# A change to a kernel

A Trainium2 kernel in raw Bass. Each change is traced through the code before it is run; then its result is given, and at the end why.

## The inputs

From the reference program:

~~~python
D_MODEL = 1024
BATCH = 1
SEQ = 512
DEPTH = 2
MIX_WIDTH = D_MODEL // 2
RET_HEADS = 4
RET_V_DIM = MIX_WIDTH // RET_HEADS
RET_QK_DIM = RET_V_DIM // 2
RET_CHUNK = 128
SC_WIDTH = MIX_WIDTH
SC_KERNEL = 3
CF_WIDTH = MIX_WIDTH
CF_KERNEL = 31
N_BRANCH = 3
D_FF = int(round(8 * D_MODEL / 3 / 256)) * 256
FFN_KERNEL = 3
ROPE_BASE = 10000.0
EPS = 1e-6
IN_SIZES = [RET_HEADS * RET_QK_DIM, RET_HEADS * RET_QK_DIM, MIX_WIDTH, MIX_WIDTH,
            SC_WIDTH, SC_WIDTH, SC_WIDTH, CF_WIDTH, CF_WIDTH, N_BRANCH * D_MODEL]
IN_WIDTH = sum(IN_SIZES)
CHUNK = 64
GM_WIDTH = 1024
GM_GROUPS = 4
GM_BLOCK = 128
MLA_HEADS = 8
MLA_NOPE = 128
MLA_ROPE = 64
MLA_VDIM = 128
MLA_QK_DIM = MLA_NOPE + MLA_ROPE
MLA_Q_RANK = 384
MLA_KV_RANK = 256
MLA_WIDTH = MLA_HEADS * MLA_VDIM
ROPE_THETA = 10000.0
Q_BLOCK = 128
LRU_WIDTH = 1280
LRU_BLOCKS = 16
LRU_BW = LRU_WIDTH // LRU_BLOCKS
LRU_C = 8.0
CONV_W = 4
N_IN = sum(IN_SIZES_2)
_drawn_inputs = setup_inputs
def setup_inputs(seed=0):
    out = dict(first_inputs(seed))
    for name, value in second_inputs(seed + 1).items():
        if name != "x":
            out[name + "_2"] = value
    return out
def setup_inputs(seed=0):
    import zlib
    import numpy as np
    out = dict(_drawn_inputs(seed))
    spreads = {}
    factors = {'cf_ln_b': 6.903,
     'pre_norm_g_2': 3.065,
     'gm_ln_g_2': 8.0,
     'gm_ln_b_2': 8.0,
     'gm_bs_2': 7.64,
     'mla_q_norm_g_2': 8.0,
     'mla_kv_norm_g_2': 8.0,
     'lru_conv_b_2': 22.772,
     'lru_b_a_2': 64.0,
     'lru_b_x_2': 64.0,
     'post_norm_g_2': 4.797}
    for name, (base, spread) in spreads.items():
        noise = np.random.default_rng([zlib.crc32(name.encode()), seed]).standard_normal(out[name].shape)
        drawn = base * np.exp(spread * noise) if base else spread * noise
        out[name] = __import__('jax').numpy.asarray(drawn.astype(out[name].dtype))
    for name, factor in factors.items():
        out[name] = (out[name] * factor).astype(out[name].dtype)
    return out
~~~

## The kernel

This version passes the check below. Parts that the changes do not touch are left out, as marked.

~~~python
from contextlib import ExitStack
import concourse.bass as bass
import numpy as np
from concourse import mybir
F32 = mybir.dt.float32
F32R = mybir.dt.float32r
ALU = mybir.AluOpType
ACT = mybir.ActivationFunctionType
AX_X = mybir.AxisListType.X
P = 128
S = 512
NT = S // P
# ... lines 13 to 19 left out
NF = 22
# ... lines 21 to 67 left out
        A, L = "w_in_2", l + 2
# ... lines 69 to 124 left out
    at, out = 0, {}
# ... lines 126 to 133 left out
NV = max(NV1, NV2)
CHUNKS = plan()
NAME = {name: c for c, (name, _) in enumerate(CHUNKS)}
WIDTH = [width(c) for c in CHUNKS]
NRAW, NSP, LA = 4, 4, 2
# ... lines 139 to 150 left out
EARLY = {0: ("0/ca0", "0/cb0", "0/ca1", "0/cb1"), 1: ("0/upg0", "0/upv0", "0/upg1", "0/upv1"),
# ... lines 152 to 162 left out
    def up(self, *events):
        self.n += self.step
        for e in events:
            Signal.value[e] = (self.sem, self.n)
        return self.sem, self.step
def at(*event):
    return Signal.value.get(event, (None, 0))
# ... lines 170 to 173 left out
    def wait_ge(self, sem, value):
        pass
# ... lines 176 to 178 left out
    def wait_ge(self, sem, value):
        assert sem is not None and value > 0, "a wait for what nothing signals"
        if self.past.get(id(sem), 0) < value:
            self.past[id(sem)] = value
            self.e.wait_ge(sem, value)
class Banks:
    def __init__(self):
        self.turn, self.held, self.tile, self.of = 0, set(), [None] * 8, {}
    def take(self, key, hold=False):
        while self.turn in self.held:
            self.turn = (self.turn + 1) % 8
        b = self.turn
        self.turn = (b + 1) % 8
        if hold:
            self.held.add(b)
        before, self.tile[b], self.of[key] = self.tile[b], key, b
        return b, before
    def let_go(self, key):
        self.held.discard(self.of[key])
    def take_from(self, key, old, hold=False):
# ... lines 199 to 201 left out
        before, self.tile[b], self.of[key] = self.tile[b], key, b
# ... lines 203 to 229 left out
    for L in (0, 1):
# ... lines 231 to 235 left out
    for L in (2, 3):
# ... lines 237 to 243 left out
ROWS_T = {B: (24, (28, 29), (30, 31), 60) for B in (0, 1, 3)}
ROWS_T.update({B: (63, (60, 61), (67, 68), 62) for B in FFN})
ROWS_T.update({B: (32, (36, 37), (38, 39), 64) for B in (5, 6)})
ROWS_AT = {"y": 0, "new0": 1, "new1": 3, "x0": 5, "x1": 7, "turn0": 7, "turn1": 8, "lo0": 9, "lo1": 10}
# ... lines 248 to 258 left out
def build(nc, x_in, wst, vec, cst, tab, gmb, gains_in, out):
    ctx = ExitStack()
    with ctx:
# ... lines 262 to 268 left out
        X = sb("X", [P, 8 * S], F32)
# ... lines 270 to 272 left out
        vt = sb("vt", [P, 2, NV], F32)
# ... lines 274 to 277 left out
        ident, ones = ct[:, 0, :], ct[:, 1, :]
# ... lines 279 to 285 left out
        def F(i, n=1):
            return view("f", F32, i * S, n * S)
# ... lines 288 to 291 left out
        def xt(t, n):
            return X[:, (2 * t + n) * S:(2 * t + n + 1) * S]
# ... lines 294 to 296 left out
        def gain(B, norm, n):
            return F(ROWS_T[B][0], 4)[:, (2 * norm + n) * S:(2 * norm + n + 1) * S]
# ... lines 299 to 306 left out
        def stat(t):
            return small(4 + t)
# ... lines 309 to 320 left out
        def vec1(L, name, n=0):
            return vt[:, L % 2, V1[name] + n:]
        def vec2(L, name, n=0):
            return vt[:, L % 2, V2[name] + n:]
        s_raw = [sem(f"s_raw{i}") for i in range(NRAW)]
        s_out = sem("s_out")
        group_done = Signal(sem("s_group_done"))
        hi_cut, lo_cut = (Signal(sem(n)) for n in ("s_hi_cut", "s_lo_cut"))
        act_tile, act_hi, act_square = (Signal(sem(n)) for n in ("s_act_tile", "s_act_hi", "s_act_square"))
        dve_tile, dve_lo, dve_tap, dve_col = (Signal(sem(n)) for n in ("s_dve_tile", "s_dve_lo", "s_dve_tap",
# ... lines 331 to 337 left out
        def landed(name):
            if name not in loads:
                loads[name] = sem(f"s_{name}")
            Signal.value[("landed", name)] = (loads[name], 16)
            return loads[name], 16
# ... lines 343 to 345 left out
        def bank(key):
            return ps[:, banks.of[key], :]
        def tensor(e, w):
            def take(key, hold=False):
                b, before = banks.take(key, hold)
                if before is not None:
                    w.wait_ge(*at("free", before))
                return ps[:, b, :]
# ... lines 354 to 357 left out
            def mm(o, a, b, start, stop):
                return e.matmul(o, a, b, start=start, stop=stop, skip_group_check=True)
# ... lines 360 to 397 left out
            def small_step(what, L=None, i=None, j=None):
                if what == "ret_turn":
# ... lines 400 to 404 left out
                    last.then_inc(*group_done.up(("done", ("rt", L, i))))
                elif what == "ln_centre":
                    o = take(("lnm", L))
                    w.wait_ge(*at("ln_sum", L))
                    mm(o, ones, F(62), True, True).then_inc(*group_done.up(("done", ("lnm", L))))
# ... lines 410 to 428 left out
            def early_second(B):
                for a in range(2):
                    for name in EARLY[B]:
# ... lines 432 to 436 left out
                        if a:
                            banks.let_go(name)
                            last.then_inc(*group_done.up(("done", name), ("closed", NAME[name])))
                banks.turn = banks.of["tr", B, 2, 0]
            def turn_rows(B, t):
                H = ROWS_T[B][2]
                for a in range(2):
                    key = ("tr", B, t, a)
                    o = take_from(key, ("y", B, t, a)) if B else take(key)
                    w.wait_ge(*at("landed", "cst"))
                    w.wait_ge(*at("h_out", B, t, a))
                    for i in range(4):
                        last = e.transpose(o[:, i * P:(i + 1) * P], F(H[a])[:, i * P:(i + 1) * P], ident)
                    last.then_inc(*group_done.up(("done", key)))
            def rows_by(B, t, n, ks, xs, h, l, cols, last_k, closes=None):
# ... lines 452 to 457 left out
                if ends:
                    last.then_inc(*group_done.up(*ends))
# ... lines 460 to 513 left out
            def gate_proj(L, b, g, p, ys, ready, first=0, kind="one"):
# ... lines 515 to 517 left out
                for j in range(8):
# ... lines 519 to 523 left out
                    if kind == "pair":
# ... lines 525 to 533 left out
                        last.then_inc(*group_done.up(("done", key), *closes))
                    else:
                        n = 8 if len(ys) == 8 else 5
                        o = None
                        for k0 in range(0, len(ys), n):
# ... lines 539 to 546 left out
                            last.then_inc(*group_done.up(("closed", NAME[name]), *ends))
            def mixer1(L):
# ... lines 549 to 556 left out
                for c in range(4):
                    slot(f"{L}/v{c}")
                    h, l = weights(f"{L}/v{c}")
                    for t in range(NT):
# ... lines 561 to 565 left out
                        if c == 3:
                            closes = (("closed", NAME[f"{L}/v3"]),) if t == NT - 1 else ()
                            last.then_inc(*group_done.up(("done", ("v", L, t)), *closes))
                        elif t == NT - 1:
                            last.then_inc(*group_done.up(("closed", NAME[f"{L}/v{c}"])))
                for h in range(4):
# ... lines 572 to 574 left out
                    for i in range(NT):
                        o = take(("qk", L, h, i))
                        mm(o[:, 0:S - P * i], F(50 + h // 2)[pr, i * P:(i + 1) * P], F(48 + h // 2)[pr, i * P:S], True,
                           True).then_inc(*group_done.up(("done", ("qk", L, h, i))))
# ... lines 579 to 586 left out
                    last.then_inc(*group_done.up(("done", ("o", L, h))))
# ... lines 588 to 603 left out
            def mixer2(L):
# ... lines 605 to 610 left out
                for p in range(2):
                    slot(f"{L}/qr{p}")
                    h, l = weights(f"{L}/qr{p}")
                    for j in range(2):
# ... lines 615 to 619 left out
                        last.then_inc(*group_done.up(("done", ("qr", L, 2 * p + j)), *closes))
                for n in range(2):
                    h, l = weights(f"{L}/vb{n}")
                    for t in range(NT):
# ... lines 624 to 630 left out
                        last.then_inc(*group_done.up(("done", ("vb", L, n, t)), *closes))
                def heads(h):
                    hi, lo = weights(f"{L}/qk{h}")
                    o = take(("qn", L, h))
                    group(o, hi, lo, [k * P for k in range(3)], qs).then_inc(*group_done.up(("done", ("qn", L, h))))
# ... lines 636 to 642 left out
                def scores(h):
# ... lines 644 to 648 left out
                    for i in range(NT):
# ... lines 650 to 654 left out
                        mm(o[:, 0:n], qr[:, b], kr_l[:, 0:n], False, True).then_inc(
                            *group_done.up(("done", ("s", L, h, i))))
                def turn(h):
                    for a, ms in enumerate(((0,), (1,), (2, 3))):
# ... lines 659 to 665 left out
                        last.then_inc(*group_done.up(("done", ("pt", L, h, a))))
                def values(h):
# ... lines 668 to 674 left out
                    last.then_inc(*group_done.up(("done", ("ob", L, h))))
                def last_gate(some):
# ... lines 677 to 681 left out
                    if some[-1] == 7:
                        last.then_inc(*group_done.up(("done", name), ("closed", NAME[name])))
# ... lines 684 to 696 left out
                for n in range(2):
                    o = [take(("va", L, n, t)) for t in range(NT)]
                    for c in range(4):
                        name = f"{L}/va{n}_{c}"
                        h, l = weights(name)
                        for t in range(NT):
# ... lines 703 to 708 left out
                            if c == 3:
                                last.then_inc(*group_done.up(("done", ("va", L, n, t)), *closes))
                            elif closes:
                                last.then_inc(*group_done.up(*closes))
# ... lines 713 to 715 left out
                for j in range(8):
# ... lines 717 to 719 left out
                    o = take(("mix", L, j))
                    w.wait_ge(*at("masked", L))
                    for b in range(NT):
                        w.wait_ge(*at("ln", L, b))
                        last = mm(o[:, b * P:(b + 1) * P], F(32 + 2 * b, 2)[:, j * P:(j + 1) * P],
                                  F(44)[:, (j // 2) * P:(j // 2 + 1) * P], True, True)
                    last.then_inc(*group_done.up(("done", ("mix", L, j))))
                gate_proj(L, "a", "a", "a", pair(16, 24, 8), ("a_lo", L))
                for hf in range(2):
                    for j in range(5 * hf, 5 * hf + 5):
                        tile(f"{L}/xc{j}", xs)
                    for j in range(5 * hf, 5 * hf + 5):
# ... lines 732 to 736 left out
                        o = take(("ra", L, j))
                        group(o, h, l, [k * P for k in range(len(ks))], xc).then_inc(
                            *group_done.up(("done", ("ra", L, j))))
                        o = take(("ri", L, j))
                        group(o, h, l, [(len(ks) + k) * P for k in range(len(ks))], xc).then_inc(
                            *group_done.up(("done", ("ri", L, j)), ("closed", NAME[f"{L}/lru{j}"])))
# ... lines 743 to 748 stand in the diff
            for L in (0, 1):
                mixer1(L)
                ffn(L)
            for L in (2, 3):
                mixer2(L)
        def scalar(e, w):
            cut_at = [0]
            def cut(upto):
                while cut_at[0] <= min(upto, len(CHUNKS) - 1):
                    c = cut_at[0]
                    cut_at[0] += 1
                    w.wait_ge(s_raw[c % NRAW], 16 * (c // NRAW + 1))
                    if c in KEPT:
                        w.wait_ge(*at(*KEPT_FROM[c]))
                    elif RING[c] >= NSP:
                        w.wait_ge(*at("closed", RING_AT[RING[c] - NSP]))
                    h, _ = split_at(c)
                    e.copy(h[:, 0:WIDTH[c]], raw[:, c % NRAW, 0:WIDTH[c]]).then_inc(*hi_cut.up(("hi", c)))
            def slot(name):
                cut(NAME[name] + LA)
                for step in BESIDE.get(NAME[name], ()):
                    small_step(*step)
            def small_step(what, L=None, i=None, j=None):
                if what == "tap" and i == 30:
                    w.wait_ge(*at("glu", L, j))
                    w.wait_ge(*at("landed", f"vec{L}"))
                    e.activation(F(20 + j), F(16 + j), ACT.Identity, bias=vec1(L, "cfb", j)[:, 0:1],
                                 scale=vec1(L, "cfw", 31 * j + 30)[:, 0:1]).then_inc(*act_tile.up(("tap", L, 30, j)))
                elif what == "ret_norm":
                    rs = small(2 + i % 2)
                    w.wait_ge(*at("r_shift", L, i))
                    for n in range(NT):
                        ts = slice(n * P, (n + 1) * P)
                        e.activation(F(40 + i)[:, ts], bank(("o", L, i))[:, ts], ACT.Identity, bias=rs[:, 4 + n:5 + n],
                                     scale=rs[:, n:n + 1]).then_inc(*act_tile.up(("r_norm", L, i, n), ("free", ("o", L, i))))
# ... lines 784 to 799 left out
                elif what == "n_squares":
                    tiles, acc, tmp = ((47, 48, 49), 61, (62, 63)) if i == "q" else ((50, 51), 67, (68,))
                    for n, f in enumerate(tiles):
                        w.wait_ge(*at("copied", L, f))
# ... lines 804 to 813 left out
            def squares(B, t, kind):
                for n in range(2):
# ... lines 816 to 818 left out
                    else:
                        w.wait_ge(*(at("x_new", B, t, n) if B else at("landed", f"x{t}")))
# ... lines 821 to 824 left out
                    e.activation(F(ROWS_T[B][3]), bank(key) if kind == "y" else xt(t, n), ACT.Square, scale=1.0 / 32,
                                 accum_out=stat(t)[:, m:m + 1]).then_inc(*act_square.up(("squares", kind, B, t, n)))
# ... lines 827 to 834 left out
            def copied(key, dst, event, *more):
                w.wait_ge(*at("done", key))
                for x in more:
                    w.wait_ge(*x)
                e.copy(dst, bank(key)).then_inc(*act_tile.up(event, ("free", key)))
            def boundary(B):
                L = LAYER[B]
                e0 = NAME[EARLY[B][0]] if B < 6 else len(CHUNKS)
# ... lines 843 to 906 left out
            def mixer1(L):
# ... lines 908 to 934 left out
                for j in range(4):
# ... lines 936 to 938 left out
                    copied(f"{L}/sc{j}", F(66), ("sc", L, j))
# ... lines 940 to 954 left out
            def ffn(L):
                for j in range(22):
                    for m, nm in enumerate(("upg", "upv")):
                        key = f"{L}/{nm}{j}"
                        slot(key)
                        w.wait_ge(*at("done", key))
                        if j > 2:
                            w.wait_ge(*at("f_lo", L, j - 3))
# ... lines 963 to 972 stand in the diff
                    hi_part(q, R(16 + j), at("f_out", L, j), ("f_hi", L, j))
                boundary(2 * L + 2)
            def mixer2(L):
                u = small(0)[:, 0:10]
                w.wait_ge(*at("landed", f"vec{L}"))
# ... lines 978 to 980 left out
                for j in range(3):
                    copied(f"{L}/cq{j}", F(47 + j), ("copied", L, 47 + j))
                for j in range(2):
                    slot(f"{L}/ckv{j}")
                    copied(f"{L}/ckv{j}", F(50 + j), ("copied", L, 50 + j))
                slot(f"{L}/kr")
                copied(f"{L}/kr", F(57), ("to_rotate", L, 4))
# ... lines 988 to 1085 left out
                for hf in range(2):
# ... lines 1087 to 1098 left out
                    def gates(t):
# ... lines 1100 to 1115 left out
                        e.activation(q, bank(("ri", L, j)), ACT.Tanh, scale=0.5, bias=cc[:, 30 + j:31 + j]).then_inc(
                            *act_tile.up(("ri_tanh", L, j), ("free", ("ri", L, j))))
# ... lines 1118 to 1123 left out
                        cut(NAME[f"{L}/lru{j}"] + NSP)
                        w.wait_ge(*at("done", f"{L}/zc{j}"))
                        e.activation(z, bank(f"{L}/zc{j}"), ACT.Tanh, scale=0.5).then_inc(*act_tile.up(("zc_tanh", L, j)))
                        cut(NAME[f"{L}/zc{j}"] + NSP)
# ... lines 1128 to 1131 left out
                        e.activation(r, r, ACT.Sqrt, scale=-1.0, bias=1.0).then_inc(*act_tile.up(("mult", L, j)))
# ... lines 1133 to 1142 left out
                        for t in ts:
                            root(t)
                        last = ts
                    for x in last:
                        c_part(x)
                def cut_merged(j):
# ... lines 1149 to 1154 stand in the diff
            h_hi(0, 0)
            h_hi(0, 1)
            squares(0, 2, "x")
            cut(1)
            squares(0, 3, "x")
            cut(2)
            h_hi(0, 2)
            h_hi(0, 3)
            cut(3)
# ... lines 1164 to 1168 left out
        def vector(e, w):
            cut_at = [0]
            def cut(upto):
                while cut_at[0] <= min(upto, len(CHUNKS) - 1):
                    c = cut_at[0]
                    cut_at[0] += 1
                    w.wait_ge(*at("hi", c))
                    h, l = split_at(c)
                    e.tensor_tensor(l[:, 0:WIDTH[c]], raw[:, c % NRAW, 0:WIDTH[c]], h[:, 0:WIDTH[c]].bitcast(F32),
                                    ALU.subtract).then_inc(*lo_cut.up(("lo", c)))
            def slot(name):
                cut(NAME[name] + LA)
# ... lines 1181 to 1185 left out
            def col(key, n, D, q, event):
                w.wait_ge(*at("done", key))
                e.tensor_scalar(q[:, 0:n], bank(key)[:, 0:n], 1.0 / D, EPS, ALU.mult, ALU.add).then_inc(
                    *dve_col.up(event, ("free", key)))
            def small_step(what, L=None, i=None, j=None):
                if what == "tap" and i < 30:
# ... lines 1192 to 1194 left out
                    e.scalar_tensor_tensor(out=C, in0=F(16 + j)[:, 0:S - s], scalar=vec1(L, "cfw", 31 * j + i)[:, 0:1],
                                           in1=C, op0=ALU.mult, op1=ALU.add).then_inc(*dve_tap.up(("tap", L, i, j)))
                elif what == "ret_norm":
# ... lines 1198 to 1208 left out
                    e.tensor_scalar(mv[:, 8:12], both[:, 1, :], EPS, None, ALU.add).then_inc(
# ... lines 1210 to 1218 left out
                elif what == "ln_centre":
                    key = ("lnm", L)
                    w.wait_ge(*at("done", key))
                    for j in range(4):
                        e.scalar_tensor_tensor(out=F(20 + j), in0=bank(key), scalar=-1.0 / 512, in1=F(20 + j),
                                               op0=ALU.mult, op1=ALU.add).then_inc(
# ... lines 1225 to 1227 left out
                elif what == "ln_out":
# ... lines 1229 to 1231 left out
                    e.scalar_tensor_tensor(out=C, in0=C, scalar=vec1(L, "lng", i)[:, 0:1], in1=bank(key), op0=ALU.mult,
                                           op1=ALU.mult).then_inc(*dve_tile.up(("ln_scaled", L, i), ("free", key)))
                    w.wait_ge(*at("ln_gate", L, i))
                    e.scalar_tensor_tensor(out=q, in0=C, scalar=vec1(L, "lnb", i)[:, 0:1], in1=q, op0=ALU.add,
                                           op1=ALU.mult).then_inc(*dve_tile.up(("ln_silu", L, i)))
# ... lines 1237 to 1239 left out
                elif what == "n_apply":
                    key = ("nrow", L, i)
                    n, src, hi, lo, tmp, gain = (3, 47, 32, 35, (64, 65, 66), "qg") if i == "q" else \
                        (2, 50, 38, 40, (55, 56), "kvg")
                    w.wait_ge(*at("done", key))
                    for k in range(n):
                        e.scalar_tensor_tensor(out=F(tmp[k]), in0=F(src + k), scalar=vec2(L, gain, k)[:, 0:1],
                                               in1=bank(key), op0=ALU.mult, op1=ALU.mult).then_inc(
                            *dve_tile.up(("n_scaled", L, i, k), ("free", key)))
                    for k in range(n):
                        lo_part(F(tmp[k]), R(hi + k), R(lo + k), at("n_hi", L, i, k), ("n_lo", L, i, k))
                elif what == "layer_norm":
# ... lines 1252 to 1259 left out
                    e.tensor_scalar(mv[:, 2:3], mv[:, 1:2], EPS, None, ALU.add).then_inc(
                        *dve_col.up(("col", "va", L, i)))
                    w.wait_ge(*at("landed", f"ln{L - 2}0"))
                    e.scalar_tensor_tensor(out=vv, in0=vv, scalar=mv[:, 0:1], in1=F(40, 2), op0=ALU.subtract,
                                           op1=ALU.mult).then_inc(*dve_tile.up(("va_gain", L, i)))
                    w.wait_ge(*at("root", "va", L, i))
                    w.wait_ge(*at("va_gain", L, i))
                    w.wait_ge(*at("landed", f"ln{L - 2}1"))
                    e.scalar_tensor_tensor(out=vv, in0=vv, scalar=mv[:, 3:4], in1=F(42, 2), op0=ALU.mult,
                                           op1=ALU.add).then_inc(*dve_tile.up(("ln", L, i)))
            def mean(B, t, kind):
                m = 0 if kind == "y" else 4
# ... lines 1272 to 1291 stand in the diff
                    e.scalar_tensor_tensor(out=F(H[n]), in0=xt(t, n), scalar=stat(t)[:, 7:8], in1=gain(B, 1, n), op0=ALU.mult,
                                           op1=ALU.mult).then_inc(*dve_tile.up(("h_out", B, t, n)))
            def h_lo(B, t):
                for a in range(2):
                    key = ("tr", B, t, a)
                    w.wait_ge(*at("h_hi", B, t, a))
                    e.tensor_tensor(parts(1, t, a), turned(key), parts(0, t, a).bitcast(F32), ALU.subtract).then_inc(
                        *dve_lo.up(("h_lo", B, t, a), ("free", key)))
            def boundary(B):
                L = LAYER[B]
                e0 = NAME[EARLY[B][0]] if B < 6 else len(CHUNKS)
                if B in FFN:
                    for k in range(NF):
# ... lines 1305 to 1314 stand in the diff
                                mean(B, t, "x")
                            if k == ROWS_AT[f"x{t}"]:
# ... lines 1317 to 1347 stand in the diff
                h_out(B, 0)
# ... lines 1349 to 1355 stand in the diff
                mean(B, 2, "x")
# ... lines 1357 to 1363 stand in the diff
                h_out(B, 3)
                h_lo(B, 3)
                cut(e0 + 5)
            def gate_proj(L, b, g, p, first=0, kind="one", cut_merged=None):
                if first == 0:
                    slot(f"{L}/gate{g}_0")
                M = 48 if L < 2 else 56
                begins = b in (0, "b")
                for j in range(8):
# ... lines 1373 to 1382 left out
                    e.tensor_tensor(F(M + j) if begins else q, q, bank(key), ALU.mult).then_inc(
                        *dve_tile.up(("free", key), *events))
# ... lines 1385 to 1388 left out
            def swapped(L, r, sin):
                q = F(SWAP_T[L // 2][r])
                w.wait_ge(*at("swap", L, r))
                w.wait_ge(*at("landed", f"sin{L}"))
                e.tensor_tensor(q, q, F(sin), ALU.mult).then_inc(*dve_tile.up(("sin", L, r)))
            def mixer1(L):
# ... lines 1395 to 1406 left out
                for h in range(4):
# ... lines 1408 to 1414 left out
                    w.wait_ge(*at("landed", f"dec{L}{h}"))
                    if h > 1:
                        w.wait_ge(*at("done", ("o", L, h - 2)))
                    for i in range(NT):
                        n, key = S - P * i, ("qk", L, h, i)
                        w.wait_ge(*at("done", key))
                        e.tensor_tensor(scored(h % 2)[:, TRI[i]:TRI[i] + n], bank(key)[:, 0:n], F(54 + h)[:, 0:n],
                                        ALU.mult).then_inc(*dve_tile.up(("decayed", L, h, i), ("free", key)))
                    if h > 1:
                        small_step("ret_out", L, h - 2)
                for j in range(4):
# ... lines 1426 to 1430 left out
                    e.tensor_tensor(q, q, bank(f"{L}/sx{j}"), ALU.mult).then_inc(
                        *dve_tile.up(("scx", L, j), ("free", f"{L}/sx{j}")))
                    for s in (1, 2):
                        w.wait_ge(*at("sc_tap", L, j, s - 1))
                        e.scalar_tensor_tensor(out=u[:, s:S], in0=q[:, 0:S - s],
                                               scalar=vec1(L, "scw", 3 * j + 2 - s)[:, 0:1], in1=u[:, s:S],
                                               op0=ALU.mult, op1=ALU.add).then_inc(*dve_tap.up(("sc_tap", L, j, s)))
# ... lines 1438 to 1440 left out
                    e.tensor_tensor(u, u, bank(f"{L}/sb{j}"), ALU.mult).then_inc(
                        *dve_tile.up(("scb", L, j), ("free", f"{L}/sb{j}")))
# ... lines 1443 to 1449 left out
            def ffn(L):
                for j in range(22):
                    for m, nm in enumerate(("upg", "upv")):
                        key = f"{L}/{nm}{j}"
                        slot(key)
                        q = F(60 + 3 * (j % 3) + m)
                        for s in (1, 2):
                            w.wait_ge(*at("f_tap", L, j, m, s - 1))
                            e.scalar_tensor_tensor(out=q[:, s:S], in0=bank(key)[:, 0:S - s],
# ... lines 1459 to 1468 stand in the diff
                    e.tensor_tensor(q, q, F(61 + 3 * (j % 3)), ALU.mult).then_inc(*dve_tile.up(("f_out", L, j)))
                    lo_part(q, R(16 + j), R(38 + j), at("f_hi", L, j), ("f_lo", L, j))
                boundary(2 * L + 2)
            def mixer2(L):
                lam = vec2(L, "lam")[:, 0:10]
# ... lines 1474 to 1482 left out
                e.tensor_scalar(d, u, 2.0, None, ALU.add).then_inc(*after())
# ... lines 1484 to 1491 left out
                for odd in (15, 13, 11, 9, 7, 5, 3):
                    inc = after()
                    e.scalar_tensor_tensor(out=pp, in0=pp, scalar=1.0 / odd, in1=z2, op0=ALU.add, op1=ALU.mult).then_inc(*inc)
                inc = after()
                e.scalar_tensor_tensor(out=pp, in0=pp, scalar=1.0, in1=z, op0=ALU.add, op1=ALU.mult).then_inc(*inc)
# ... lines 1497 to 1499 left out
                e.scalar_tensor_tensor(out=d, in0=pp, scalar=2.0, in1=d, op0=ALU.mult, op1=ALU.add).then_inc(*inc)
# ... lines 1501 to 1507 left out
                def gate_head(h):
                    key, z = f"{L}/zb{h}", F(ZB_AT[h])
                    w.wait_ge(*at("z_tanh", L, h))
                    e.scalar_tensor_tensor(out=z, in0=z, scalar=1.0, in1=bank(key), op0=ALU.add, op1=ALU.mult).then_inc(
# ... lines 1512 to 1547 left out
                def scores(h):
                    mx, rs = small(2 * (h % 2)), small(2 * (h % 2) + 1)
                    for i in range(NT):
# ... lines 1551 to 1553 left out
                        e.memset(o[0:64, i * P + 64:(i + 1) * P], -1e30).then_inc(*dve_tile.up(("s_mask", L, h, i)))
# ... lines 1555 to 1561 left out
                    e.reciprocal(rs[:, 4:8], rs[:, 0:4]).then_inc(*dve_tile.up(("s_recip", L, h)))
# ... lines 1563 to 1594 left out
                w.wait_ge(*at("landed", f"ws{L - 2}0"))
# ... lines 1596 to 1603 left out
                for j in range(8):
# ... lines 1605 to 1610 left out
                    w.wait_ge(*at("landed", f"ws{L - 2}1"))
                    if j > 2:
                        w.wait_ge(*at("a_hi", L, j - 3))
                    e.tensor_tensor(q[:, :].rearrange("p (b i) -> p b i", b=NT),
                                    bank(key)[:, :].rearrange("p (b i) -> p b i", b=NT), bs, ALU.add).then_inc(
# ... lines 1616 to 1624 left out
                for hf in range(2):
                    for t in range(5):
# ... lines 1627 to 1630 left out
                        for s in (1, 2, 3):
                            w.wait_ge(*at("xc_tap", L, j, s - 1))
                            e.scalar_tensor_tensor(out=x_[:, s:S], in0=o[:, 0:S - s],
                                                   scalar=vec2(L, "cw", 4 * j + 3 - s)[:, 0:1], in1=x_[:, s:S],
                                                   op0=ALU.mult, op1=ALU.add).then_inc(
                                *dve_tap.up(("xc_tap", L, j, s), ("free", key)))
                        lo_part(x_, R(21 + t), R(26 + t), at("xc_hi", L, j), ("xc_lo", L, j))
                    def gates(t):
# ... lines 1639 to 1643 left out
                        e.tensor_scalar(r, r, 1.0, None, ALU.min).then_inc(*dve_tile.up(("a2_min", L, j)))
                        e.scalar_tensor_tensor(out=q, in0=q, scalar=1.0, in1=F(16 + t), op0=ALU.add,
                                               op1=ALU.mult).then_inc(*dve_tile.up(("ix", L, j)))
                        cut(NAME[f"{L}/lru{j}"] + NSP)
                        w.wait_ge(*at("zc_tanh", L, j))
                        e.scalar_tensor_tensor(out=z, in0=z, scalar=1.0, in1=bank(f"{L}/zc{j}"), op0=ALU.add,
                                               op1=ALU.mult).then_inc(
                            *dve_tile.up(("zc_silu", L, j), ("free", f"{L}/zc{j}")))
                        cut(NAME[f"{L}/zc{j}"] + NSP)
                    def scan(t):
# ... lines 1654 to 1657 left out
                        e.scalar_tensor_tensor(out=r, in0=r, scalar=0.5, in1=q, op0=ALU.mult, op1=ALU.mult).then_inc(
                            *dve_tile.up(("bterm", L, j)))
                        w.wait_ge(*at("bterm", L, j))
                        e.tensor_tensor_scan(q, a_, r, 0.0, ALU.mult, ALU.add).then_inc(*dve_tile.up(("c_scan", L, j)))
                        w.wait_ge(*at("c_scan", L, j))
                        e.scalar_tensor_tensor(out=q, in0=q, scalar=0.5, in1=z, op0=ALU.mult, op1=ALU.mult).then_inc(
                            *dve_tile.up(("c_out", L, j)))
# ... lines 1665 to 1675 left out
                            scan(t)
                        last = ts
                    for x in last:
                        c_part(x)
                def cut_merged(j):
                    lo_part(F(56 + j), R(16 + j), R(24 + j), at("m_hi", L, j), ("m_lo", L, j))
# ... lines 1682 to 1692 stand in the diff
            mean(0, 2, "x")
            h_out(0, 2)
            cut(2)
            mean(0, 3, "x")
            h_out(0, 3)
            h_lo(0, 2)
            h_lo(0, 3)
            cut(3)
# ... lines 1701 to 1705 left out
        def gpsimd(e, w):
# ... lines 1707 to 1710 left out
            def small_step(what, L=None, i=None, j=None):
# ... lines 1712 to 1720 left out
                elif what == "ln_sum":
# ... lines 1722 to 1725 left out
                    e.tensor_tensor(acc, F(20), F(21), ALU.add).then_inc(*pool_sum.up(("ln_sum2", L)))
                    w.wait_ge(*at("ln_sum2", L))
                    e.tensor_tensor(acc, acc, F(22), ALU.add).then_inc(*pool_sum.up(("ln_sum3", L)))
                    w.wait_ge(*at("ln_sum3", L))
                    e.tensor_tensor(acc, acc, F(23), ALU.add).then_inc(*pool_sum.up(("ln_sum", L)))
                elif what == "ln_centre":
                    for j in (1, 2, 3):
# ... lines 1733 to 1735 left out
                        e.tensor_tensor(F(62), F(62), F(62 + j), ALU.add).then_inc(*pool_sum.up(("ln_added", L, j)))
                elif what == "ln_root":
                    root(small(0), small(1), NT, at("col", "ln", L), ("root", "ln", L))
                elif what == "n_squares":
                    acc, tmp = (61, (62, 63)) if i == "q" else (67, (68,))
                    for n, t in enumerate(tmp):
# ... lines 1742 to 1744 left out
                        e.tensor_tensor(F(acc), F(acc), F(t), ALU.add).then_inc(
# ... lines 1746 to 1758 left out
            def roped(L, r, cos):
                t, q = F(ROPE_T[L // 2][r]), F(SWAP_T[L // 2][r])
                w.wait_ge(*at("landed", f"cos{L}"))
# ... lines 1762 to 1765 left out
                e.tensor_tensor(q if L < 2 else t, t, q, ALU.add).then_inc(*pool_tile.up(("roped", L, r)))
            def gains(B):
                w.wait_ge(*at("f_lo", LAYER[B], NF - 1) if B in FFN else at("done", ("pr", LAYER[B], 2 if B < 5 else "c", 7)))
                e.dma_start(F(ROWS_T[B][0], 4), gains_in[B]).then_inc(*landed(f"gain{B}"))
# ... lines 1770 to 1781 left out
            def add_gated(L, b, cut_merged=False):
                M = 48 if L < 2 else 56
                before = {1: 0, 2: 1, "a": "b", "c": "a"}[b]
                for j in range(8):
# ... lines 1786 to 1788 left out
                    e.tensor_tensor(F(M + j), F(M + j), gate_at(L, b, j), ALU.add).then_inc(*pool_sum.up(*events))
            def mixer1(L):
                if L:
                    w.wait_ge(*at("done", ("y", 2, 3, 1)))
                for i in range(2):
                    e.dma_start(F(52 + i), tab[:, i * S:(i + 1) * S]).then_inc(*landed(f"{('cos', 'sin')[i]}{L}"))
                for h in range(4):
                    e.dma_start(F(54 + h), tab[:, (2 + h) * S:(3 + h) * S]).then_inc(*landed(f"dec{L}{h}"))
                e.dma_start(vt[:, 1 - L, :], vec[L + 1]).then_inc(*landed(f"vec{L + 1}"))
# ... lines 1798 to 1813 left out
            def mixer2(L):
                w.wait_ge(*at("done", ("y", L + 2, 3, 1)))
                w.wait_ge(*at("x_new", L + 2, 3, 1))
                for i in range(2):
                    e.dma_start(F(59 + i), tab[:, i * S:(i + 1) * S]).then_inc(*landed(f"{('cos', 'sin')[i]}{L}"))
                if L == 2:
                    e.dma_start(vt[:, 1, :], vec[3]).then_inc(*landed("vec3"))
# ... lines 1821 to 1827 left out
                for i in range(2):
                    e.dma_start(F(40 + 2 * i, 2), gmb[L - 2, :, 2 * i * S:(2 * i + 2) * S]).then_inc(
                        *landed(f"ln{L - 2}{i}"))
                for i in range(2):
                    e.dma_start(F(44 + i), gmb[L - 2, :, (4 + i) * S:(5 + i) * S]).then_inc(*landed(f"ws{L - 2}{i}"))
                for i in range(4):
                    small_step("layer_norm", L, i)
                for j in range(8):
                    q, q2 = F(49 + j % 3), F(52 + j % 2)
                    w.wait_ge(*at("u_mix", L, j))
                    w.wait_ge(*at("za_silu", L, j))
                    e.tensor_tensor(q, q, q2, ALU.mult).then_inc(*pool_tile.up(("a_prod", L, j)))
# ... lines 1840 to 1846 stand in the diff
                ffn(L)
# ... lines 1848 to 1857 stand in the diff
                for i in range(4):
                    e.dma_start(q[32 * i:32 * i + 32, :], t[32 * (i ^ 1):32 * (i ^ 1) + 32, :]).then_inc(
                        *swap_done[r].up(*((("swap", L, r),) if i == 3 else ())))
            for c in range(len(CHUNKS)):
                if c >= NRAW:
                    w.wait_ge(*at("lo", c - NRAW))
# ... lines 1864 to 1873 stand in the diff
        for s in signals:
            s.n = 0
        banks.__init__()
        for program, engine in programs:
            program(engine, Waits(engine))
# ... lines 1879 to 1899 left out
def cols(x):
    return x.reshape(-1, P).T
# ... lines 1902 to 1927 left out
    after = [None] + [a[n][l] for l in range(2) for n in ("norm_mix_post", "norm_ffn_post")] + list(a["post_norm_g_2"])
    before = [a[n][l] for l in range(2) for n in ("norm_mix_pre", "norm_ffn_pre")] + list(a["pre_norm_g_2"]) + [None]
    for B in range(7):
# ... lines 1931 to 1948 left out
def kernel(**inputs):
# ... lines 1950 to 1952 left out
    cst, tab = constants()
# ... lines 1954 to 1969 left out
~~~

## The check

Each version is built for the chip and then run in the instruction-level simulator with its race detector on. The run must end, and the outputs must be finite and agree with the reference within bounds. A version can fail by a data race, a semaphore race, a deadlock, NaN or inf, wrong values, a read of memory that it has not written, or a refusal by the build. The simulator fills memory that was never written with NaN and refuses most reads of bytes that still belong to an earlier tile.

## Change 1, to the kernel above

~~~diff
--- before.py
+++ after.py
@@ -743,6 +743,11 @@
                         tile(f"{L}/zc{j}", xs)
                 gate_proj(L, "c", "c", "c", pair(32, 42, 10), ("c_lo", L))
                 boundary(L + 3, pair(16, 24, 8))
+            w.wait_ge(*at("landed", "cst"))
+            w.wait_ge(*at("landed", "gain0"))
+            for n in range(2):
+                o = take(("gain", n))
+                mm(o, ones, F(ROWS_T[0][0], 2)[:, n * S:(n + 1) * S], True, True).then_inc(*group_done.up(("done", ("gain", n))))
             turn_rows(0, 0)
             turn_rows(0, 1)
             after(0, ("e0", "e1", "t2", "t3", "e2", "e3"))
@@ -963,10 +968,7 @@
                         e.activation(F(60 + 3 * (j % 3) + m), bank(key), ACT.Copy,
                                      scale=vec1(L, "fcw", 3 * (22 * m + j) + 2)[:, 0:1]).then_inc(
                             *act_tile.up(("f_tap", L, j, m, 0)))
-                    if j < 2:
-                        cut(NAME[f"{L}/upg3"] + j)
-                    if j == NF - 1:
-                        cut(NAME[f"{L}/dn0_3"])
+                        cut(NAME[key] + NSP)
                     w.wait_ge(*at("f_tap", L, j, 0, 2))
                     q = F(62 + 3 * (j % 3))
                     e.activation(q, F(60 + 3 * (j % 3)), ACT.Sigmoid).then_inc(*act_tile.up(("f_gate", L, j)))
@@ -1149,6 +1151,8 @@
                     hi_part(F(56 + j), R(16 + j), at("merged", L, j), ("m_hi", L, j), at("done", ("ri", L, 9)))
                 gate_proj(L, "c", "c", "c", cut_merged=cut_merged)
                 boundary(L + 3)
+            for n in range(2):
+                copied(("gain", n), gain(0, 1, n), ("gain0", n))
             for t in range(2):
                 squares(0, t, "x")
             cut(0)
@@ -1272,20 +1276,29 @@
                 w.wait_ge(*at("squares", kind, B, t, 1))
                 e.tensor_scalar(stat(t)[:, m + 2:m + 3], stat(t)[:, m:m + 1], stat(t)[:, m + 1:m + 2], EPS, ALU.add,
                                 ALU.add).then_inc(*dve_col.up(("mean", kind, B, t)))
+            def y_mean(B, t):
+                T = ROWS_T[B][1]
+                w.wait_ge(*at("landed", f"gain{B}"))
+                for n in range(2):
+                    key = ("y", B, t, n)
+                    w.wait_ge(*at("squares", "y", B, t, n))
+                    if n:
+                        mean(B, t, "y")
+                    if t:
+                        w.wait_ge(*at("x_new", B, t - 1, n))
+                    e.tensor_tensor(F(T[n]), gain(B, 0, n), bank(key), ALU.mult).then_inc(
+                        *dve_tile.up(("y_gained", B, t, n), ("free", key)))
             def renew(B, t):
                 T = ROWS_T[B][1]
                 w.wait_ge(*at("root", "y", B, t))
-                w.wait_ge(*at("landed", f"gain{B}"))
                 for n in range(2):
-                    key = ("y", B, t, n)
-                    e.scalar_tensor_tensor(out=F(T[n]), in0=bank(key), scalar=stat(t)[:, 3:4], in1=gain(B, 0, n), op0=ALU.mult,
-                                           op1=ALU.mult).then_inc(*dve_tile.up(("y_out", B, t, n), ("free", key)))
-                    w.wait_ge(*at("y_out", B, t, n))
-                    e.tensor_tensor(xt(t, n), xt(t, n), F(T[n]), ALU.add).then_inc(*dve_tile.up(("x_new", B, t, n)))
+                    w.wait_ge(*at("y_gained", B, t, n))
+                    e.scalar_tensor_tensor(out=xt(t, n), in0=F(T[n]), scalar=stat(t)[:, 3:4], in1=xt(t, n), op0=ALU.mult,
+                                           op1=ALU.add).then_inc(*dve_tile.up(("x_new", B, t, n)))
             def h_out(B, t):
                 H = ROWS_T[B][2]
                 w.wait_ge(*at("root", "x", B, t))
-                w.wait_ge(*at("landed", f"gain{B}"))
+                w.wait_ge(*(at("landed", f"gain{B}") if B else at("gain0", 1)))
                 for n in range(2):
                     if t:
                         w.wait_ge(*at("done", ("tr", B, t - 1, n)))
@@ -1305,10 +1318,9 @@
                         slot(f"{L}/dn0_{k}")
                     for k in range(NF):
                         cut(min(NAME[f"{L}/dn1_{k}"] + LA, e0 - 1))
-                        if k == ROWS_AT["y"]:
-                            mean(B, 0, "y")
-                            mean(B, 1, "y")
                         for t in range(2):
+                            if k == ROWS_AT[f"new{t}"] - 1:
+                                y_mean(B, t)
                             if k == ROWS_AT[f"new{t}"]:
                                 renew(B, t)
                             if k == ROWS_AT[f"new{t}"] + 1:
@@ -1317,31 +1329,31 @@
                                 h_out(B, t)
                             if k == ROWS_AT[f"lo{t}"]:
                                 h_lo(B, t)
-                    mean(B, 2, "y")
+                    y_mean(B, 2)
                     cut(e0)
                     renew(B, 2)
                     cut(e0 + 1)
-                    mean(B, 3, "y")
+                    y_mean(B, 3)
+                    cut(e0 + 2)
                     mean(B, 2, "x")
-                    cut(e0 + 2)
                     renew(B, 3)
                     h_out(B, 2)
                     mean(B, 3, "x")
+                    cut(e0 + 3)
                     h_out(B, 3)
-                    cut(e0 + 3)
                     h_lo(B, 2)
                     h_lo(B, 3)
                     cut(e0 + 5)
                     return
                 for c, n in WO:
                     cut(min(NAME[f"{L}/wo{c}{n}"] + LA, e0))
-                mean(B, 0, "y")
-                mean(B, 1, "y")
+                y_mean(B, 0)
                 renew(B, 0)
+                y_mean(B, 1)
                 renew(B, 1)
                 if B == 6:
                     for t in (2, 3):
-                        mean(B, t, "y")
+                        y_mean(B, t)
                         renew(B, t)
                     return
                 mean(B, 0, "x")
@@ -1349,7 +1361,7 @@
                 mean(B, 1, "x")
                 h_lo(B, 0)
                 h_out(B, 1)
-                mean(B, 2, "y")
+                y_mean(B, 2)
                 cut(e0 + 1)
                 renew(B, 2)
                 h_lo(B, 1)
@@ -1357,7 +1369,7 @@
                 cut(e0 + 2)
                 h_out(B, 2)
                 cut(e0 + 3)
-                mean(B, 3, "y")
+                y_mean(B, 3)
                 renew(B, 3)
                 mean(B, 3, "x")
                 h_lo(B, 2)
@@ -1459,10 +1471,7 @@
                                                    scalar=vec1(L, "fcw", 3 * (22 * m + j) + 2 - s)[:, 0:1],
                                                    in1=q[:, s:S], op0=ALU.mult, op1=ALU.add).then_inc(
                                 *dve_tap.up(("f_tap", L, j, m, s), ("free", key)))
-                    if j < 2:
-                        cut(NAME[f"{L}/upg3"] + j)
-                    if j == NF - 1:
-                        cut(NAME[f"{L}/dn0_3"])
+                        cut(NAME[key] + NSP)
                     q = F(62 + 3 * (j % 3))
                     w.wait_ge(*at("f_gate", L, j))
                     w.wait_ge(*at("f_prod", L, j))
@@ -1682,11 +1691,12 @@
                 gate_proj(L, "c", "c", "c", cut_merged=cut_merged)
                 boundary(L + 3)
             e.memset(half, -0.5).then_inc(*dve_col.up(("half",)))
-            for t in range(2):
-                mean(0, t, "x")
+            e.memset(F(ROWS_T[0][0], 2), 0.0).then_inc(*dve_tile.up(("gain0_empty",)))
+            mean(0, 0, "x")
             h_out(0, 0)
+            mean(0, 1, "x")
+            h_out(0, 1)
             cut(0)
-            h_out(0, 1)
             h_lo(0, 0)
             h_lo(0, 1)
             cut(1)
@@ -1840,7 +1850,8 @@
                 add_gated(L, "a")
                 add_gated(L, "c")
                 boundary(L + 3)
-            e.dma_start(F(ROWS_T[0][0], 4)[:, 2 * S:4 * S], gains_in[0, :, 2 * S:4 * S]).then_inc(*landed("gain0"))
+            w.wait_ge(*at("gain0_empty"))
+            e.dma_start(F(ROWS_T[0][0], 2)[0:1, :], gains_in[0, 0:1, 2 * S:4 * S]).then_inc(*landed("gain0"))
             roots(0, ("x", 0), ("x", 1), ("x", 2), ("x", 3))
             for L in (0, 1):
                 mixer1(L)
@@ -1848,10 +1859,11 @@
             for L in (2, 3):
                 mixer2(L)
         def sync(e, w):
+            def rows_in(i):
+                e.dma_start(X[:, 2 * i * S:(2 * i + 2) * S], x_in[:, 2 * i * S:(2 * i + 2) * S]).then_inc(*landed(f"x{i}"))
             e.dma_start(ct[:, :, :].rearrange("p a b -> p (a b)"), cst).then_inc(*landed("cst"))
-            for i in range(4):
-                e.dma_start(X[:, 2 * i * S:(2 * i + 2) * S], x_in[:, 2 * i * S:(2 * i + 2) * S]).then_inc(*landed(f"x{i}"))
-            e.dma_start(vt[:, 0, :], vec[0]).then_inc(*landed("vec0"))
+            rows_in(0)
+            rows_in(1)
             def swap(L, r):
                 t, q = F(ROPE_T[L // 2][r]), F(SWAP_T[L // 2][r])
                 w.wait_ge(*at("to_rotate", L, r))
@@ -1864,10 +1876,16 @@
                 for L, r in SWAP_AT.get(c, ()):
                     swap(L, r)
                 e.dma_start(raw[:, c % NRAW, 0:WIDTH[c]], wst[c, :, 0:WIDTH[c]]).then_inc(s_raw[c % NRAW], 16)
+                if c == 1:
+                    rows_in(2)
+                    rows_in(3)
+                if c == NRAW - 1:
+                    e.dma_start(vt[:, 0, :], vec[0]).then_inc(*landed("vec0"))
             for t in range(NT):
-                w.wait_ge(*at("x_new", 6, t, 1))
-                e.dma_start(out[:, 2 * t * S:(2 * t + 2) * S], X[:, 2 * t * S:(2 * t + 2) * S]).then_inc(s_out, 16)
-            w.wait_ge(s_out, 16 * NT)
+                for n in range(2):
+                    w.wait_ge(*at("x_new", 6, t, n))
+                    e.dma_start(out[:, (2 * t + n) * S:(2 * t + n + 1) * S], xt(t, n)).then_inc(s_out, 16)
+            w.wait_ge(s_out, 32 * NT)
         programs = ((tensor, nc.tensor), (scalar, nc.scalar), (vector, nc.vector), (gpsimd, nc.gpsimd), (sync, nc.sync))
         for program, _ in programs:
             program(Dry(), DryWaits())
~~~

### Trace

1. The hunks, in diff order.
- tensor: after waits on `cst` and `gain0`, two `ones` matmuls into new banks `("gain", n)`.
- scalar ffn: two conditional cuts replaced by `cut(NAME[key] + NSP)` per key.
- scalar start: two `copied` calls from bank to `gain(0, 1, n)`, that is F(26) and F(27).
- vector: new `y_mean` writes `F(T[n])` from bank times gain and frees the bank; `renew` reads `F(T[n])` and updates `xt`; `h_out` waits `("gain0", 1)` for B = 0.
- vector boundary: means, renews and cuts reordered.
- vector ffn: same cut change. Vector start: memset of F(24, 2), reordered start.
- gpsimd: the `gain0` load becomes one row, after `gain0_empty`.
- sync: x and vec0 loads reordered; the output goes in eight halves, with final wait `32 * NT`.

2. Gain broadcast, bytes. `e.memset(F(ROWS_T[0][0], 2), 0.0)` zeroes F(24), F(25) on all partitions. The DMA waits `gain0_empty`, then writes `[0:1, :]`, 1 x 1024 from `gains_in[0, 0:1, 2 * S:4 * S]`; the shapes agree. PE waits the DMA's full 16, and that DMA was issued after the memset's completion, so both writers are ordered before the matmul. With `ones` as stationary, every output partition receives row 0 plus 127 zeros. `ln_centre` already scales a `ones` product by -1/512, which fits ones of value 1. The output is 512 fp32, one bank. The packing lines of `gains_in` are left out; this gain multiplies `xt`, whose dim 0 holds tokens, so equal rows are implied rather than printed.

3. Who writes F(26), F(27) before `h_out(0, 0)`? `copied(("gain", n), gain(0, 1, n), ("gain0", n))` waits `done`, writes, and signals. `h_out` waits `("gain0", 1)`, the later ACT increment, which covers n = 0 on the same monotone signal. No reader is left on `landed gain0` except PE. The name `gain` reassigned in `n_apply` is local to `small_step`, so `h_out` still calls the function.

4. Do the extra banks upset the rotation? They take banks 0 and 1. Then `tr` rows 0 and 1 take 2–5, the held e0, e1 take over 2, 3, t2 takes 6, 7, t3 takes 0, 1 after `("free", ("gain", n))`, and e2, e3 take over 4, 5. The earlier sequence was the same, shifted by two. `banks.turn = banks.of["tr", B, 2, 0]` shifts too, and `take_from` goes by key. The free event exists because `copied` emits it.

5. Start-up cycle? DVE issues both memsets before any wait on squares. GpSimd waits the second memset, then issues the DMA; PE, then ACT, then squares follow. DVE `mean(0,0)`, `h_out(0,0)`, `mean(0,1)`, `h_out(0,1)`: the last waits `tr` 0 0, which needs `h_out(0,0)` only. `cut(0)` comes after. Sync issues chunks 0, 1, x2, x3, chunks 2, 3, vec0, and only at c = 4 waits `lo` 0. Nothing before `cut(0)` needs chunk 4. The first user of vec0, ACT's `tap`, waits its own semaphore with `landed vec{L}`.

6. `y_mean` on PSUM. For n = 0 it waits `squares y 0`, so ACT's read of that bank has completed before DVE reads it; ACT may then be on n = 1, another live bank. At n = 1 `mean` waits `squares y 1` before the read. The free now comes from the gain multiply, which follows both readers. One operand in PSUM and one in SBUF, fp32 out: legal.

7. Overwriting T. For t > 0, `x_new(B, t-1, n)` is awaited, and that instruction is the last reader of `F(T[n])`. For t = 0 the write moves earlier than `root y`. In FFN, T is F(60), F(61), the tap tiles of j = 21. Their last readers, the sigmoid, the product and `f_out`, precede `f_hi` and `f_lo` 21, which the down matmuls consume before `y` is done. In the other boundaries T is 28, 29 or 36, 37. The old T write happened while rows 2 and 3 were not yet awaited, so the output matmul's operands cannot lie there without the earlier version racing; the tiles left out prevent a stronger statement. For mixer2, `gains` waits `pr c 7`, after the 32–51 operands are consumed, and `y_mean` waits that load.

8. `renew`: RAW on T is closed by `w.wait_ge(*at("y_gained", B, t, n))`, and `stat(t)[:, 3:4]` by `root y`. In place on `xt` with identical patterns. Algebra: T·rstd + x, with T = gain·y, equals the old form up to rounding.

9. FFN boundary trips. k = 0: `y_mean(0)`. k = 1: `renew(0)`. k = 2: `mean(0, x)`, then `y_mean(1)`. k = 3: `renew(1)`. Mean x 0 now comes before mean y 1. Can that block? GpSimd's order of roots is left out; if y 1 stands before x 0 it merely waits for k = 2, and `h_out(0)` needing root x 0 comes after. `squares x 0` needs `x_new` 0 from k = 1. No cycle follows.

10. The tail: y_mean 2, renew 2, y_mean 3, `cut(e0+2)`, mean x 2, renew 3, h_out 2, mean x 3, `cut(e0+3)`, h_out 3. `cut(e0+3)` waits `hi`, which ACT must issue without needing h_out 3. ACT's boundary lines are left out, so this order is undecided on the page. Should ACT place `h_hi(3)` before that cut, the engines would wait on each other. The ring itself asks only for chunk e0-1 closed.

11. FFN cuts. For the key at chunk N, chunk N+4 needs `closed` of N; ACT has just awaited `done` of N, and PE closes it without further help. Raw N+4 waits `lo` N, done in an earlier cut. DVE reaches its cut after the taps; ACT issues hi N+4 right after the tap DVE awaits. Trips: j = 0 reaches e0+4, e0+5 (already cut), j = 1 e0+6, e0+7 as before, j = 21 dn0_2, dn0_3 as before. DVE frees banks before its cut, so PE is not starved. This closes.

12. Output: eight DMAs of 16 give 128 = 32·4, and only the total is awaited. Each half waits its own `x_new`, while DVE works on other columns.

13. Weighing. No printed line fails. The riskiest new access is the earlier write of `F(T[n])`, closed by the wait on `x_new(B, t-1, n)` and, at t = 0, by `squares y`. The remaining doubt is the unseen ACT order around `cut(e0+3)`. A pass is expected.

Verdict before the run: it passes the check (chance of passing: 85 in 100).

### Result

The version passed the check. It also gave the right result on a Trainium2 chip.

## Why change 1 passed

A near version failed with a data race:

~~~text
RaceCondition: Single-core race (core 0)
WRITE(f14336_512_159) without proper synchronization with prior op READ(f14336_512_159) which is DVE instruction #368, but this WRITE is only synchronized with DVE instructions through #367.
[cut]
~~~

From that version to this one:

~~~diff
--- before.py
+++ after.py
@@ -1285,4 +1285,6 @@
                     if n:
                         mean(B, t, "y")
+                    if t:
+                        w.wait_ge(*at("x_new", B, t - 1, n))
                     e.tensor_tensor(F(T[n]), gain(B, 0, n), bank(key), ALU.mult).then_inc(
                         *dve_tile.up(("y_gained", B, t, n), ("free", key)))
~~~

The delicate place is the row tile `F(T[n])`. In `y_mean` the vector engine overwrites it for row t, while `renew` for row t-1 reads it as `in0=F(T[n])`.

The line that holds it is `w.wait_ge(*at("x_new", B, t - 1, n))` under `if t:`. `x_new` is raised by the reading instruction itself, so the overwrite starts after that read completes. At t = 0 the line is skipped.

The near version lacks just these two lines. Its message reports a WRITE of `f14336_512_159` unordered with a READ, DVE instruction #368, covered only through #367. 14336 = 28·512, so the tile is F(28), T[0] of B in (0, 1, 3). The pair is likely `renew(1, 0)` at n = 0 (#368) and `y_mean(1, 1)` at n = 0: the last DVE completion awaited before that write would be `y_gained` of n = 1, just ahead of #368.

The kernel before the change had no such line. There `y_out` and `x_new` alternated on `dve_tile`, so the wait on the next `y_out` also covered the previous `x_new`. With both multiplies ahead of both `renew` instructions, that cover is gone.

The rule, that one DVE instruction behind another still needs a wait before overwriting what it reads, comes from the message. The near version on a chip: not run.

The trace in hindsight. The forecast was right. Step 7 decided it: it names `x_new(B, t-1, n)` as the last reader of `F(T[n])`, the wait whose absence broke the near version.

Step 11 is false in "j = 1 e0+6, e0+7 as before". With the chunk order the step assumes, the old `cut(NAME[f"{L}/upg3"] + j)` reached e0+6 at j = 0 and e0+7 at j = 1; now both come at j = 1.

The result settles step 10's doubt, the scalar order around `cut(e0+3)`, and step 9's unseen order of roots: neither deadlocked. Step 2's equal gain rows, step 4's order inside `after`, step 7's other readers of 28, 29, 36 and 37, and step 11's chunk order rested on left-out lines; the check found no fault there.

To carry over. When a change moves a same-engine write of a reused tile ahead of other instructions, recheck which awaited semaphore value covers the tile's last read, since a wait that covered it through the old instruction order may no longer do so.
